# A change to a kernel

A Trainium2 kernel in Tile for eight cores. Each change is traced through the code before it is run; then its result is given, and at the end why.

## The inputs

From the reference program:

~~~python
D_MODEL = 1024
BATCH = 1
SEQ = 512
DEPTH = 1
GRID_W = 64
CTX_LEN = 256
EPS = 1e-6
N_MOD = 6
SSD_HEADS = 16
SSD_HEAD_DIM = 64
SSD_INNER = SSD_HEADS * SSD_HEAD_DIM
SSD_GROUPS = 2
SSD_REP = SSD_HEADS // SSD_GROUPS
SSD_STATE = 128
SSD_CONV = 5
SSD_CHUNK = 128
SSD_XBC = SSD_INNER + 2 * SSD_GROUPS * SSD_STATE
CONV_DIM = 768
CONV_WIDTH = 31
POOL_DIM = 768
POOL_WINDOWS = (2, 4, 8, 16)
POOL_GROUPS = len(POOL_WINDOWS)
POOL_GROUP_DIM = POOL_DIM // POOL_GROUPS
POOL_OUT_DIM = D_MODEL // POOL_GROUPS
N_BRANCH = 3
FFN_HIDDEN = -(-(8 * D_MODEL) // (3 * 256)) * 256
IN_WIDTHS = (SSD_INNER, SSD_XBC, 2 * SSD_HEADS, 2 * CONV_DIM, POOL_DIM, N_BRANCH * D_MODEL)
IN_DIM = sum(IN_WIDTHS)
SPLIT_POINTS = tuple(int(v) for v in np.cumsum(IN_WIDTHS)[:-1])
kernel_name = 'hybrid_ssd_conformer_pool_dit_block'
_first_inputs = setup_float32
~~~

The reference program's inputs, by name, type and shape, before any split over the cores:

~~~text
x: bfloat16 [1, 512, 1024]
c: bfloat16 [1, 1024]
ctx: bfloat16 [1, 256, 1024]
c_ctx: bfloat16 [1024]
w_ada: bfloat16 [1, 1024, 6144]
b_ada: bfloat16 [1, 6144]
norm1_g: bfloat16 [1, 1024]
norm2_g: bfloat16 [1, 1024]
w_in: bfloat16 [1, 1024, 7968]
ssd_conv_w: bfloat16 [1, 5, 1536]
ssd_conv_b: bfloat16 [1, 1536]
ssd_a_log: bfloat16 [1, 2, 16]
ssd_dt_bias: bfloat16 [1, 2, 16]
ssd_d: bfloat16 [1, 16]
ssd_norm_g: bfloat16 [1, 1024]
ssd_w_out: bfloat16 [1, 1024, 1024]
cv_dw_w: bfloat16 [1, 31, 768]
cv_dw_b: bfloat16 [1, 768]
cv_ln_g: bfloat16 [1, 768]
cv_ln_b: bfloat16 [1, 768]
cv_w_out: bfloat16 [1, 768, 1024]
pool_w: bfloat16 [1, 4, 192, 256]
pool_scale: bfloat16 [1, 1024]
w_out: bfloat16 [1, 1024, 1024]
ffn_w_gate: bfloat16 [1, 1024, 2816]
ffn_w_up: bfloat16 [1, 1024, 2816]
ffn_w_down: bfloat16 [1, 2816, 1024]
final_g: bfloat16 [1024]
~~~

## The kernel

This version passes the check below. Parts that the changes do not touch are left out, as marked.

~~~python
import numpy as np
import ml_dtypes
from concourse import mybir
import concourse.bass as bass
BF = mybir.dt.bfloat16
F32 = mybir.dt.float32
AF = mybir.ActivationFunctionType
ALU = mybir.AluOpType
ALL = ("core_a", "core_b", "hbm")
WORLD = [list(range(8))]
EPS = 1e-6
C_BC, C_B0, C_A, C_B1, C_XS, C_DT, C_Z, C_POOL, C_G, NCOL = 0, 64, 128, 224, 256, 384, 416, 544, 736, 1120
def input_shard_spec():
    return {
        "x": (None, ALL, None),
        "ctx": (None, ALL, None),
        "c": (None, ALL),
        "c_ctx": (ALL,),
        "w_ada": (None, ALL, None),
        "ssd_w_out": (None, None, ALL),
        "cv_dw_w": (None, None, ALL),
        "cv_dw_b": (None, ALL),
# ... lines 23 to 33 left out
def _consts():
# ... lines 35 to 50 left out
    id4 = np.tile(np.eye(32, dtype=np.float32), (4, 1))
    cbf = np.concatenate([ident, id4, ph, blk, np.ones((128, 2), np.float32), np.tile(maskf, (1, 4)), np.tile(maskb, (1, 4)),
# ... lines 53 to 59 left out
        lo, hi = w // 2, w - 1 - w // 2
# ... lines 61 to 68 left out
def kernel(tc, ins, outs):
    nc = tc.nc
    V, S, P, T = nc.vector, nc.scalar, nc.gpsimd, nc.tensor
    X = mybir.AxisListType.X
# ... lines 73 to 79 left out
    ET = mybir.EngineType
    with tc.sbuf_pool(name="sb", bufs=1) as sb, tc.psum_pool(name="ps", bufs=6) as pp, tc.psum_pool(name="ps2", bufs=1) as pp2, \
# ... lines 82 to 86 left out
        def st(shape, dt=BF, name=None):
            return sb.tile(list(shape), dt, name=name, tag=share.get(name, name))
        def bank(shape, dt=F32):
            return pp.tile(list(shape), dt, tag="bank", name="bank")
        def gather(dst, src, pattern, stream, **kw):
            with tc.collective(replica_groups=WORLD, shared_outs=[dst], sems=1, stream=stream) as cc:
                inc = cc.remote_dma_broadcast_einops(dst, src, remote_sem=cc.sems[0], repeat=pattern, **kw)
                cc.wait_inc(cc.sems[0], inc, acquire=[dst])
        def after(ins_, dep):
            tc.add_manual_dep(ins_.ins, dep.ins.name,
                              mybir.DependencyInfo(mybir.DependencyClass.Sync, mybir.DependencyReason.DATA), reason="order")
        nrs = [0]
        def rsqrt(dst, v):
            nrs[0] += 1
            shp = list(v.shape)
            hi = st(shp, mybir.dt.int32, name=f"nri{nrs[0]}")
            V.tensor_scalar(hi[:], v.bitcast(mybir.dt.int32), 1, None, op0=ALU.logical_shift_right)
            yi = st(shp, mybir.dt.int32, name=f"nry{nrs[0]}")
            V.tensor_scalar(yi[:], hi[:], -1, 0x5F3759DF, op0=ALU.mult, op1=ALU.add)
            y = yi[:].bitcast(F32)
            t = st(shp, F32, name=f"nrt{nrs[0]}")
            for it in range(2):
                V.tensor_tensor(t[:], y, y, op=ALU.mult)
                V.scalar_tensor_tensor(t[:], t[:], -0.5, v, op0=ALU.mult, op1=ALU.mult)
                o = dst if it == 1 else y
                V.scalar_tensor_tensor(o, t[:], 1.5, y, op0=ALU.add, op1=ALU.mult)
        dmy = st([1, 4], F32, name="dmy")
        dmo = st([1, 4], F32, name="dmo")
        epst = st([128, 1], F32, name="epst")
        V.memset(epst[:], EPS)
        V.memset(dmy[:], 1.0)
        def table(func):
            S.activation(dmo[:], dmy[:], func)
        xin = st([96, 1024], name="xin")
# ... lines 121 to 129 left out
        S.dma_start(out=cc2[:, 0:1], in_=ins["c"].rearrange("o p -> p o"))
        nc.sync.dma_start(out=xin[64:96, :], in_=ins["ctx"][0])
        S.dma_start(out=cc2[:, 1:2], in_=ins["c_ctx"].rearrange("(p o) -> p o", o=1))
        S.dma_start(out=cbf[:, 0:168], in_=d_cbf[:, 0:168])
# ... lines 134 to 138 left out
        def wload(col, n, expr):
            return nc.sync.dma_start(out=win[:, :, col:col + n], in_=wsrc[:, :, bass.ds(expr, n)])
# ... lines 141 to 189 left out
        id32 = c32[:, 0:128]
# ... lines 191 to 205 left out
        for i_ in range(2):
            V.tensor_scalar(xn[:, 512 * i_:512 * i_ + 512], xin[:, 512 * i_:512 * i_ + 512], rs1[:], None, op0=ALU.mult)
        wzp = bank([128, 512])
        for _ in range(5):
# ... lines 210 to 228 left out
        for _ in range(3):
# ... lines 230 to 242 left out
        def wcv_build(eng, b):
            eng.tensor_tensor(wcv[:, b], id4.unsqueeze(1).unsqueeze(1).to_broadcast([128, 9, 4, 32]),
                              tab[:, b, :].rearrange("p (s q) -> p s q", q=4)[:, :, ::-1].unsqueeze(3).to_broadcast([128, 9, 4, 32]), op=ALU.mult)
# ... lines 246 to 250 left out
        for _ in range(7):
# ... lines 252 to 275 left out
        KO = (0, 2, 1, 4, 3, 6, 5, 7)
# ... lines 277 to 281 left out
        nc.sync.dma_start(out=c32[:], in_=d_c32[:, :])
        def proj(c0, m, lo, n):
            ps = bank([128, 512])
            for i, k in enumerate(KO):
                T.matmul(ps[0:m, 0:n], lhsT=win[:, k, c0:c0 + m], rhs=hT[:, k, lo:lo + n], start=(i == 0), stop=(i == 7))
            return ps
# ... lines 288 to 299 left out
        def dt_mm(j):
            for i, k in enumerate(KO):
                T.matmul(dps[:, j, :], lhsT=hT[:, k, 128 * j:128 * j + 128], rhs=win[:, k, C_DT:C_DT + 32], start=(i == 0), stop=(i == 7))
# ... lines 303 to 407 left out
        cbs = {}
        def decay_sel(j):
            cbs[j] = bank([128, 4, 128])
            T.matmul(cbs[j][:].rearrange("p c t -> p (c t)"), lhsT=cbf[0:12, 1192 + 128 * j:1192 + 128 * j + 128], rhs=rows[:], start=True, stop=True)
            S.activation(ec[:, j, :], cbs[j][:].rearrange("p c t -> p (c t)"), AF.Exp)
        def decay_exp(j):
            for c in range(4):
                T.matmul(cbs[j][:, c, :], lhsT=rows[:, 128 * c:128 * c + 128], rhs=nsel[:, 128 * j:128 * j + 128], start=False, stop=True, skip_group_check=True)
            T.matmul(cbs[j][:].rearrange("p c t -> p (c t)"), lhsT=ident, rhs=(maskf4 if j < 2 else maskb4), start=False, stop=True, skip_group_check=True)
            S.activation(gl[:, j].rearrange("p c t -> p (c t)"), cbs[j][:].rearrange("p c t -> p (c t)"), AF.Exp)
        def cd_mul(e, j):
            e.tensor_tensor(cd[:, j, :], ec[:, j, :], bcal[:, 2 + j % 2, 0:512], op=ALU.mult)
        def gl_mul(j):
            return V.tensor_tensor(gl[:, j].rearrange("p c t -> p (c t)"), gl[:, j].rearrange("p c t -> p (c t)"), gsb[:, j % 2, :], op=ALU.mult)
# ... lines 422 to 428 left out
        xs = st([128, 768], name="xs")
# ... lines 430 to 458 left out
        for c in range(6):
            T.transpose(xtp[:, c, :], xs[:, 128 * c:128 * c + 128], ident)
        xw = st([128, 6, 2, 2, 64], name="xw")
        xdt = st([128, 2, 4, 2, 64], name="xdt")
        for d in range(2):
            V.tensor_tensor(xw[:, :, :, d, :], xtp[:].rearrange("p c (g i) -> p c g i", g=2),
                            wdt[:, :, 2 * d:2 * d + 2].unsqueeze(3).to_broadcast([128, 6, 2, 64]), op=ALU.mult)
        decay_exp(0)
        decay_exp(1)
        btx = bank([128, 2, 2, 128], BF)
        for g in range(2):
            for c in range(2):
                T.transpose(btx[:, g, c, :], bcal[:, g, 128 * (4 + c):128 * (4 + c) + 128], ident)
        S.copy(btok[:, :, 4:6, :], btx[:])
        gl_mul(0)
        gl_mul(1)
        ps_a = proj(C_A, 128, 0, 512)
        xt = st([128, 6, 2, 64], name="xt")
        S.copy(xt[:].rearrange("p c g i -> p c (g i)"), xtp[:])
        S.activation(thb[64:96, :], ps_a[96:128, :], AF.Tanh, scale=0.5)
        u = st([96, 512], name="u")
        V.scalar_tensor_tensor(u[:], thb[:], 1.0, ps_a[0:96, :], op0=ALU.add, op1=ALU.mult)
        cd_mul(P, 1)
        def uq_copy(e, b, q):
            src = u[32 * b:32 * b + 32, :].rearrange("c (r t q) -> c q r t", r=8, q=4)[:, q]
            (e.copy if e is S else e.tensor_copy)(uq[32 * q:32 * q + 32, b, :, 4:20], src)
        for b in range(3):
            uq_copy(P, b, 2)
            uq_copy(P, b, 3)
            uq_copy(V, b, 0)
            uq_copy(S if b == 2 else V, b, 1)
        for d in range(2):
            P.tensor_tensor(xdt[:, d], xt[:, 0:4], dt[:, 0:4, 2 * d:2 * d + 2].unsqueeze(3).to_broadcast([128, 4, 2, 64]), op=ALU.mult)
        decay_sel(2)
        s_ctx = bank([128, 2, 4, 64])
        s_lat = pp2.tile([128, 2, 8, 64], F32, tag="slat", name="slat")
        for g in range(2):
            for c in range(2):
                T.matmul(s_ctx[:, g, c:4 - c:3 - 2 * c, :], lhsT=btok[:, g, 4 + c, :], rhs=xw[:, 4 + c, g], start=True, stop=True)
        for g in range(2):
            for c in range(4):
                T.matmul(s_lat[:, g, c:8 - c:7 - 2 * c, :], lhsT=btok[:, g, c, :], rhs=xw[:, c, g], start=True, stop=True)
        decay_sel(3)
        decay_exp(2)
        decay_exp(3)
        ps_z = proj(C_Z, 128, 0, 512)
        thz = st([128, 512], name="thz")
        S.activation(thz[:], ps_z[:], AF.Tanh, scale=0.5)
        table(AF.Sqrt)
        zs = st([128, 512], name="zs")
        uc = st([128, 3, 128], name="uc")
# ... lines 510 to 540 left out
        ysta = st([128, 8, 8], F32, name="ysta")
        def y_mm(h):
            yps = bank([128, 256])
            lo = 256 * h
            T.matmul(yps[:], lhsT=ddg[:], rhs=xs[:, lo:lo + 256], start=True, stop=True)
            for c in (2 * h, 2 * h + 1):
                for g in range(2):
                    o = yps[64 * g:64 * g + 64, 128 * (c - 2 * h):128 * (c - 2 * h) + 128]
                    for d in range(2):
                        j = 2 * d + g
                        T.matmul(o, lhsT=xdt[:, d, c, g, :], rhs=gl[:, j, c, :], start=False, stop=True, skip_group_check=True)
                        T.matmul(o, lhsT=prev[:, (c if d == 0 else 3 - c), g, d, :], rhs=cd[:, j, 128 * c:128 * c + 128], start=False, stop=True,
                                 skip_group_check=True)
            V.tensor_tensor(yz[:, lo:lo + 256], yps[:], zs[:, lo:lo + 256], op=ALU.mult)
            S.activation(ysq[:, lo:lo + 256], yz[:, lo:lo + 256], AF.Square)
            return V.tensor_scalar(yg[:, lo:lo + 256], yz[:, lo:lo + 256], vt2[:, 0:1], None, op0=ALU.mult)
        def y_stat(h):
            lo = 256 * h
            ysp = bank([128, 2, 2])
            for c in range(2):
                T.matmul(ysp[:, c, :], lhsT=ysq[:, lo + 128 * c:lo + 128 * c + 128], rhs=blk2, start=True, stop=True)
            V.tensor_copy(yst[:, h], ysp[:])
        def y_send(h):
            gather(yall[h][:], yg[:, 256 * h:256 * h + 256], "R p f -> S p R f", f"y{h}")
        csq = bank([128, 2, 4])
        for i_, t_ in enumerate((uc, ucq)):
            for b in range(3):
                T.matmul(csq[:, i_, :], lhsT=t_[:, b, :], rhs=ph4, start=(b == 0), stop=(b == 2))
        cst = st([128, 8], F32, name="cst")
        V.tensor_copy(cst[:], csq[:].rearrange("p a c -> p (a c)"))
        csta = st([128, 8, 8], F32, name="csta")
        gather(csta[:], cst[:], "R p c -> S p R c", "cst")
        y_mm(0)
        y_send(0)
        y_mm(1)
        y_stat(0)
        y_stat(1)
        gather(ysta[:], yst[:].rearrange("p h c g -> p (h c g)"), "R p c -> S p R c", "ys")
        y_send(1)
        ptok = st([128, 4, 192], name="ptok")
        def pool_in(j2):
            pps = bank([128, 2, 192])
            for j in range(2):
                for k in range(8):
                    T.matmul(pps[:, j, :], lhsT=hT[:, k, 128 * (2 * j2 + j):128 * (2 * j2 + j) + 128], rhs=win[:, k, C_POOL:C_POOL + 192],
                             start=(k == 0), stop=(k == 7))
            return S.copy(ptok[:, 2 * j2:2 * j2 + 2, :], pps[:])
        pool_in(0)
        lst = st([128, 2, 4], F32, name="lst")
        V.tensor_reduce(lst[:].rearrange("p a c -> p (a c)"), csta[:].rearrange("p r c -> p c r"), axis=X, op=ALU.add)
        lv = st([128, 4], F32, name="lv")
        V.tensor_tensor(lv[:], lst[:, 0], lst[:, 0], op=ALU.mult)
        V.scalar_tensor_tensor(lv[:], lst[:, 1], 768.0, lv[:], op0=ALU.mult, op1=ALU.subtract)
        V.tensor_scalar(lv[:], lv[:], 0.0, None, op0=ALU.max)
        S.activation(lv[:], lv[:], AF.Sqrt, bias=epst[:], scale=1.0 / (768.0 * 768.0))
        table(AF.Silu)
        lr = st([128, 4], F32, name="lr")
        V.reciprocal(lr[:], lv[:])
        lre = st([128, 2, 4, 32], F32, name="lre")
        V.scalar_tensor_tensor(lre[:, 1], lst[:, 0].unsqueeze(2).to_broadcast([128, 4, 32]), 1.0 / 768, lr[:].unsqueeze(2).to_broadcast([128, 4, 32]),
                               op0=ALU.mult, op1=ALU.mult)
        V.tensor_copy(lre[:, 0], lr[:].unsqueeze(2).to_broadcast([128, 4, 32]))
        pool_in(1)
        lbp = bank([128, 2, 128])
        for i_ in range(2):
            T.matmul(lbp[:, i_, :], lhsT=lre[:, i_].rearrange("p a c -> p (a c)"), rhs=id32, start=True, stop=True)
        un = st([128, 3, 128], F32, name="un")
        V.tensor_tensor(un[:], uc[:], lbp[:, 0:1, :].to_broadcast([128, 3, 128]), op=ALU.mult)
        V.tensor_tensor(un[:], un[:], lbp[:, 1:2, :].to_broadcast([128, 3, 128]), op=ALU.subtract)
        usp = st([128, 3, 128], name="usp")
        us = st([96, 512], name="us")
        for b in range(3):
            S.activation(usp[:, b, :], un[:, b, :], AF.Silu, bias=vt2[:, 9 + b:10 + b], scale=vt2[:, 6 + b:7 + b])
            for q in range(4):
                e = S if q == 3 else V
                (e.copy if e is S else e.tensor_copy)(us[32 * b:32 * b + 32, :].rearrange("c (t q) -> c q t", q=4)[:, q], usp[32 * q:32 * q + 32, b, :])
        uall = st([96, 8, 512], name="uall")
        gather(uall[:], us[:], "R p f -> S p R f", "u")
        mp2 = bank([128, 32])
        for j in range(32):
            T.matmul(mp2[:, j:j + 1], lhsT=wada[:, 2048 + 128 * j:2176 + 128 * j], rhs=sc[:, 0:1], start=True, stop=True)
        mst2 = st([128, 32], F32, name="mst2")
        V.tensor_copy(mst2[:], mp2[:])
        mpa2 = st([128, 8, 32], F32, name="mpa2")
        gather(mpa2[:], mst2[:], "R p c -> S p R c", "mods2")
        thg = st([128, 3, 512], name="thg")
        mg = st([128, 3, 512], name="mg")
        rb = st([128, 512], name="rb")
        yre = st([128, 2, 2, 2, 64], F32, name="yre")
        yr = st([128, 2, 2, 2], F32, name="yr")
        mgs = st([128, 512], name="mgs")
        mga = [st([128, 8, 256], name=f"mga{h}") for h in range(2)]
        def gate(h, b):
            ps = proj(C_G + 128 * b, 128, 256 * h, 256)
            return S.activation(thg[:, b, 256 * h:256 * h + 256], ps[:, 0:256], AF.Tanh, scale=0.5)
        pT = st([96, 2, 512], name="pT")
        def pool_mix(h):
            lo = 256 * h
            for i_ in range(2):
                ppp = bank([128, 256])
                for c in range(4):
                    T.matmul(ppp[0:96, :], lhsT=ptok[:, c, 96 * i_:96 * i_ + 96], rhs=pm[:, c, lo:lo + 256], start=(c == 0), stop=(c == 3))
                V.tensor_tensor(pT[:, i_, lo:lo + 256].rearrange("p (r t) -> p r t", t=64), ppp[0:96, :].rearrange("p (r t) -> p r t", t=64),
                                pcb[0:96, 4 * h:4 * h + 4].unsqueeze(2).to_broadcast([96, 4, 64]), op=ALU.mult)
        def pool_out(h):
            lo = 256 * h
            ypp = bank([128, 256])
            for i_ in range(2):
                T.matmul(ypp[:], lhsT=wpo[:, i_, :], rhs=pT[:, i_, lo:lo + 256], start=(i_ == 0), stop=(i_ == 1))
            V.scalar_tensor_tensor(mg[:, 2, lo:lo + 256], thg[:, 2, lo:lo + 256], 1.0, ypp[:], op0=ALU.add, op1=ALU.mult)
            V.tensor_scalar(mg[:, 2, lo:lo + 256], mg[:, 2, lo:lo + 256], vt2[:, 1:2], None, op0=ALU.mult)
        def y_norm():
            V.tensor_reduce(yr[:].rearrange("p h c g -> p (h c g)"), ysta[:].rearrange("p r c -> p c r"), axis=X, op=ALU.add)
            yv = st([128, 8], F32, name="yv")
            V.tensor_scalar(yv[:], yr[:].rearrange("p h c g -> p (h c g)"), 1.0 / 2048, EPS, op0=ALU.mult, op1=ALU.add)
            yrr = st([128, 8], F32, name="yrr")
            rsqrt(yrr[:], yv[:])
            V.tensor_scalar(yre[:], yrr[:].rearrange("p (h c g) -> p h c g", h=2, c=2).unsqueeze(4).to_broadcast([128, 2, 2, 2, 64]), 0.5, None, op0=ALU.mult)
        def y_norm2(h):
            lo = 256 * h
            rbp = bank([128, 256])
            for c in range(2):
                T.matmul(rbp[:, 128 * c:128 * c + 128], lhsT=yre[:, h, c].rearrange("p g i -> p (g i)"), rhs=id32, start=True, stop=True)
            S.copy(rb[:, lo:lo + 256], rbp[:])
            for k in range(8):
                e = P if h == 0 and k in (2, 5) else V
                e.tensor_tensor(yall[h][:, k, :], yall[h][:, k, :], rb[:, lo:lo + 256], op=ALU.mult)
        def out_proj(h):
            lo = 256 * h
            ysso = bank([128, 256])
            for i, k in enumerate((0, 1, 3, 2, 4, 6, 7, 5)):
                T.matmul(ysso[:], lhsT=wso[:, k, :], rhs=yall[h][:, k, :], start=(i == 0), stop=(i == 7))
            V.scalar_tensor_tensor(mg[:, 0, lo:lo + 256], thg[:, 0, lo:lo + 256], 1.0, ysso[:], op0=ALU.add, op1=ALU.mult)
            V.tensor_tensor(mg[:, 2, lo:lo + 256], mg[:, 2, lo:lo + 256], mg[:, 0, lo:lo + 256], op=ALU.add)
            yco = bank([128, 256])
            for k in range(8):
                T.matmul(yco[:], lhsT=wco[:, k, :], rhs=uall[:, k, lo:lo + 256], start=(k == 0), stop=(k == 7))
            V.scalar_tensor_tensor(mg[:, 1, lo:lo + 256], thg[:, 1, lo:lo + 256], 1.0, yco[:], op0=ALU.add, op1=ALU.mult)
            V.tensor_tensor(mgs[:, lo:lo + 256], mg[:, 1, lo:lo + 256], mg[:, 2, lo:lo + 256], op=ALU.add)
            gather(mga[h][:], mgs[:, lo:lo + 256], "R p f -> S p R f", f"m{h}")
        y_norm()
        gate(0, 1)
        g02 = gate(0, 2)
        wg = st([128, 8, 352], name="wg")
        after(nc.sync.dma_start(out=wg[:], in_=ins["ffn_w_gate"][0].rearrange("(k p) n -> p k n", p=128)), g02)
        gate(0, 0)
        pool_mix(0)
        y_norm2(0)
        pool_out(0)
        out_proj(0)
        mo = st([128, 4, 8], F32, name="mo")
        V.tensor_reduce(mo[:].rearrange("p m k -> p (m k)"), mpa2[:].rearrange("p r c -> p c r"), axis=X, op=ALU.add)
        V.tensor_tensor(mo[:], mo[:], vt[:, 16:48].rearrange("p (m k) -> p m k", m=4), op=ALU.add)
        sh2 = st([128, 8], name="sh2")
        V.tensor_copy(sh2[:], mo[:, 1, :])
        V.scalar_tensor_tensor(mo[:, 2, :], mo[:, 2, :], 1.0, vt[:, 56:64], op0=ALU.add, op1=ALU.mult)
        mow8 = st([128, 4, 8], F32, name="mow8")
        V.tensor_tensor(mow8[:], mo[:], oh[:].unsqueeze(1).to_broadcast([128, 4, 8]), op=ALU.mult)
        mow = st([128, 4], F32, name="mow")
        V.tensor_reduce(mow[:], mow8[:], axis=X, op=ALU.add)
        V.tensor_scalar(mow[:, 0:1], mow[:, 0:1], 0.5, None, op0=ALU.mult)
        x1 = st([128, 512], F32, name="x1")
        x1s = st([128, 512], name="x1s")
        x1q = st([128, 512], name="x1q")
        xst = st([128, 2, 2], F32, name="xst")
        x1a = [st([128, 8, 256], name=f"x1a{h}") for h in range(2)]
        xsta = [st([128, 8, 2], F32, name=f"xsta{h}") for h in range(2)]
        def x1_mm(h):
            lo = 256 * h
            wops = bank([128, 256])
            for k in range(8):
                T.matmul(wops[:], lhsT=wo[:, k, :], rhs=mga[h][:, k, :], start=(k == 0), stop=(k == 7))
            V.scalar_tensor_tensor(x1[:, lo:lo + 256], wops[:], mow[:, 0:1], xres[:, lo:lo + 256], op0=ALU.mult, op1=ALU.add)
            S.activation(x1q[:, lo:lo + 256], x1[:, lo:lo + 256], AF.Square)
            V.tensor_scalar(x1s[:, lo:lo + 256], x1[:, lo:lo + 256], mow[:, 2:3], None, op0=ALU.mult)
        def x1_send(h):
            lo = 256 * h
            xsp2 = bank([128, 2])
            for c in range(2):
                T.matmul(xsp2[:, c:c + 1], lhsT=x1q[:, lo + 128 * c:lo + 128 * c + 128], rhs=ones1, start=True, stop=True)
            V.tensor_copy(xst[:, h], xsp2[:])
            gather(xsta[h][:], xst[:, h], "R p c -> S p R c", f"xs{h}")
            gather(x1a[h][:], x1s[:, lo:lo + 256], "R p f -> S p R f", f"x{h}")
        TG = ((0, 256), (256, 128), (384, 128))
        hid = st([128, 3, 512], name="hid")
        sg = st([128, 3, 512], name="sg")
        r2b = st([128, 512], name="r2b")
        hida = [st([128, 3, 8, n], name=f"hida{t}") for t, (_, n) in enumerate(TG)]
        fb = st([128, 6], F32, name="fb")
        def ffn_bias():
            fbp = bank([128, 6])
            for q in range(6):
                w = wg if q < 3 else wu
                t0, m = 128 * (q % 3), (96 if q % 3 == 2 else 128)
                for k in range(8):
                    T.matmul(fbp[0:m, q:q + 1], lhsT=w[:, k, t0:t0 + m], rhs=sh2[:, k:k + 1], start=(k == 0), stop=(k == 7))
            for q0 in (0, 3):
                V.tensor_copy(fb[:, q0:q0 + 2], fbp[:, q0:q0 + 2])
                V.tensor_copy(fb[0:96, q0 + 2:q0 + 3], fbp[0:96, q0 + 2:q0 + 3])
        r2s = {}
        def ffn_norm_a(h):
            v = st([128, 2], F32, name=f"v2{h}")
            V.tensor_reduce(v[:], xsta[h][:].rearrange("p r c -> p c r"), axis=X, op=ALU.add)
            r2s[h] = st([128, 2], F32, name=f"r2{h}")
            if h == 0:
                S.activation(v[:], v[:], AF.Sqrt, bias=epst[:], scale=1.0 / 1024)
                table(AF.Silu)
                V.reciprocal(r2s[h][:], v[:])
            else:
                V.tensor_scalar(v[:], v[:], 1.0 / 1024, EPS, op0=ALU.mult, op1=ALU.add)
                rsqrt(r2s[h][:], v[:])
        def ffn_norm_b(h):
            lo = 256 * h
            r2p = bank([128, 256])
            for c in range(2):
                T.matmul(r2p[:, 128 * c:128 * c + 128], lhsT=r2s[h][:, c:c + 1].to_broadcast([128, 128]), rhs=id32, start=True, stop=True)
            V.tensor_copy(r2b[:, lo:lo + 256], r2p[:])
            for k in range(8):
                V.tensor_tensor(x1a[h][:, k, :], x1a[h][:, k, :], r2b[:, lo:lo + 256], op=ALU.mult)
        def xcols(t, k):
            lo, n = TG[t]
            return x1a[lo // 256][:, k, lo % 256:lo % 256 + n]
        def ffn_g(t, q):
            lo, n = TG[t]
            t0, m = 128 * q, (96 if q == 2 else 128)
            gp = bank([128, n])
            for k in range(8):
                T.matmul(gp[0:m, :], lhsT=wg[:, k, t0:t0 + m], rhs=xcols(t, k), start=(k == 0), stop=(k == 7))
            S.activation(sg[0:m, q, lo:lo + n], gp[0:m, :], AF.Silu, bias=fb[0:m, q:q + 1])
        def ffn_u(t, q):
            lo, n = TG[t]
            t0, m = 128 * q, (96 if q == 2 else 128)
            up_ = bank([128, n])
            for k in range(8):
                T.matmul(up_[0:m, :], lhsT=wu[:, k, t0:t0 + m], rhs=xcols(t, k), start=(k == 0), stop=(k == 7))
            V.scalar_tensor_tensor(hid[0:m, q, lo:lo + n], up_[0:m, :], fb[0:m, 3 + q:4 + q], sg[0:m, q, lo:lo + n], op0=ALU.add, op1=ALU.mult)
            if t == 0:
                gather(hida[t][0:m, q], hid[0:m, q, lo:lo + n], "R p f -> S p R f", f"h{t}{q}")
            elif q == 1:
                gather(hida[t][:, 0:2], hid[:, 0:2, lo:lo + n], "R p q f -> S p q R f", f"h{t}{q}")
            elif q == 2:
                gather(hida[t][0:m, q], hid[0:m, q, lo:lo + n], "R p f -> S p R f", f"h{t}{q}")
        def ffn_q(t, q):
            ffn_g(t, q)
            ffn_u(t, q)
        x2 = st([128, 512], F32, name="x2")
        x2q = st([128, 512], name="x2q")
        x2g = st([128, 512], name="x2g")
        fst = st([128, 4], F32, name="fst")
        x2t = st([128, 4, 128], name="x2t")
        fall = [st([128, n // 128, 1024], name=f"fall{t}") for t, (_, n) in enumerate(TG)]
        fsta = [st([128, 8, n // 128], F32, name=f"fsta{t}") for t, (_, n) in enumerate(TG)]
        fo = st([128, 4, 1024], name="fo")
        dps_ = {}
        def down(t, q):
            lo, n = TG[t]
            m = 96 if q == 2 else 128
            if q == 0:
                dps_[t] = pp2.tile([128, n], F32, tag="slat", name="down") if t == 0 else bank([128, n])
            for k in range(8):
                T.matmul(dps_[t][:], lhsT=wd[0:m, q, k, :], rhs=hida[t][0:m, q, k, :], start=(q == 0 and k == 0), stop=(q == 2 and k == 7))
        def fin(t):
            lo, n = TG[t]
            V.scalar_tensor_tensor(x2[:, lo:lo + n], dps_[t][:], mow[:, 3:4], x1[:, lo:lo + n], op0=ALU.mult, op1=ALU.add)
            S.activation(x2q[:, lo:lo + n], x2[:, lo:lo + n], AF.Square)
            V.tensor_scalar(x2g[:, lo:lo + n], x2[:, lo:lo + n], vt2[:, 2:3], None, op0=ALU.mult)
        def fin_send(t):
            lo, n = TG[t]
            c0, c1 = lo // 128, (lo + n) // 128
            fsp = bank([128, 2])
            ptf = bank([128, 2, 128], BF)
            for c in range(c0, c1):
                T.transpose(ptf[:, c - c0, :], x2g[:, 128 * c:128 * c + 128], ident)
            for c in range(c0, c1):
                T.matmul(fsp[:, c - c0:c - c0 + 1], lhsT=x2q[:, 128 * c:128 * c + 128], rhs=ones1, start=True, stop=True)
            V.tensor_copy(x2t[:, c0:c1], ptf[:, 0:c1 - c0])
            S.copy(fst[:, c0:c1], fsp[:, 0:c1 - c0])
            gather(fsta[t][:], fst[:, c0:c1], "R p c -> S p R c", f"fs{t}")
            gather(fall[t][:], x2t[:, c0:c1], "R p j c -> S p j (R c)", f"f{t}")
        def store(t):
            lo, n = TG[t]
            c0, c1 = lo // 128, (lo + n) // 128
            r3 = st([128, c1 - c0], F32, name=f"r3{t}")
            V.tensor_reduce(r3[:], fsta[t][:].rearrange("p r c -> p c r"), axis=X, op=ALU.add)
            S.activation(r3[:], r3[:], AF.Sqrt, bias=epst[:], scale=1.0 / 1024)
            V.reciprocal(r3[:], r3[:])
            for c in range(c0, c1):
                S.mul(fo[:, c, 640:1024], fall[t][:, c - c0, 640:1024], r3[:, c - c0:c - c0 + 1])
                V.tensor_scalar(fo[:, c, 0:640], fall[t][:, c - c0, 0:640], r3[:, c - c0:c - c0 + 1], None, op0=ALU.mult)
                nc.sync.dma_start(out=out[128 * c:128 * c + 128, :], in_=fo[:, c, :])
        g11 = gate(1, 1)
        wu = st([128, 8, 352], name="wu")
        after(nc.sync.dma_start(out=wu[:], in_=ins["ffn_w_up"][0].rearrange("(k p) n -> p k n", p=128)), g11)
        gate(1, 2)
        pxc = bank([128, 512], BF)
        for r in range(8):
            T.transpose(pxc[:, 64 * r:64 * r + 64], xr[:, r, :], ident[0:64, 0:64])
        xres = st([128, 512], name="xres")
        S.copy(xres[:], pxc[:])
        g10 = gate(1, 0)
        wd = st([128, 3, 8, 128], name="wd")
        wdsrc = ins["ffn_w_down"][0].rearrange("(r h) n -> h r n", h=352)
        for q in range(3):
            m = 96 if q == 2 else 128
            after(nc.sync.dma_start(out=wd[0:m, q], in_=wdsrc[128 * q:128 * q + m]), g10)
        table(AF.Sqrt)
        x1_mm(0)
        x1_send(0)
        pool_mix(1)
        y_norm2(1)
        pool_out(1)
        out_proj(1)
        ffn_bias()
        ffn_norm_a(0)
        ffn_norm_b(0)
        ffn_q(0, 0)
        x1_mm(1)
        ffn_g(0, 1)
        x1_send(1)
        ffn_u(0, 1)
        ffn_norm_a(1)
        ffn_q(0, 2)
        ffn_norm_b(1)
        ffn_q(1, 0)
        ffn_q(1, 1)
        down(0, 0)
        ffn_q(1, 2)
        down(0, 1)
        ffn_q(2, 0)
        ffn_q(2, 1)
        down(0, 2)
        fin(0)
        ffn_g(2, 2)
        table(AF.Sqrt)
        ffn_u(2, 2)
        fin_send(0)
        for q in range(3):
            down(1, q)
        fin(1)
# ... lines 880 to 888 left out
~~~

## The check

Each version is built for the chip and then run in the instruction-level simulator with its race detector on. The run must end, and the outputs must be finite and agree with the reference within bounds. A version can fail by a data race, a semaphore race, a deadlock, NaN or inf, wrong values, a read of memory that it has not written, or a refusal by the build. The simulator fills memory that was never written with NaN and refuses most reads of bytes that still belong to an earlier tile. Tile gives a tile its slot at its first write; tiles of one tag take their slots in the order in which the code first writes them, while other ready work may be reordered; a deadlock over slots is found when the kernel is built. The race detector takes semaphore waits and drains, with what follows from them, as order. Queue order serves between TensorE's matmuls and transposes, except in the row-tile case below; on another engine it does not order a compute instruction's write after an earlier compute instruction's read, whatever the distance. It also counts as data races, when nothing orders them, two engines on one PSUM bank and 32-partition quadrant, reads included; two matmuls from different row tiles of one tiling mode into one bank and quadrant; and two Pool instructions in which different Q7 cores both read or both write the same 16 partitions, the cores being counted from each operand's start partition. A wait on an engine's compute instruction covers its earlier compute instructions. Most reads of SBUF or PSUM bytes last written under another tensor's name are refused, padding included.

## Change 1, to the kernel above

~~~diff
--- before.py
+++ after.py
@@ -96,20 +96,28 @@
             tc.add_manual_dep(ins_.ins, dep.ins.name,
                               mybir.DependencyInfo(mybir.DependencyClass.Sync, mybir.DependencyReason.DATA), reason="order")
         nrs = [0]
-        def rsqrt(dst, v):
+        def rsqrt_steps(dst, v):
             nrs[0] += 1
             shp = list(v.shape)
             hi = st(shp, mybir.dt.int32, name=f"nri{nrs[0]}")
             V.tensor_scalar(hi[:], v.bitcast(mybir.dt.int32), 1, None, op0=ALU.logical_shift_right)
+            yield
             yi = st(shp, mybir.dt.int32, name=f"nry{nrs[0]}")
             V.tensor_scalar(yi[:], hi[:], -1, 0x5F3759DF, op0=ALU.mult, op1=ALU.add)
+            yield
             y = yi[:].bitcast(F32)
             t = st(shp, F32, name=f"nrt{nrs[0]}")
             for it in range(2):
                 V.tensor_tensor(t[:], y, y, op=ALU.mult)
+                yield
                 V.scalar_tensor_tensor(t[:], t[:], -0.5, v, op0=ALU.mult, op1=ALU.mult)
+                yield
                 o = dst if it == 1 else y
                 V.scalar_tensor_tensor(o, t[:], 1.5, y, op0=ALU.add, op1=ALU.mult)
+                yield
+        def rsqrt(dst, v):
+            for _ in rsqrt_steps(dst, v):
+                pass
         dmy = st([1, 4], F32, name="dmy")
         dmo = st([1, 4], F32, name="dmo")
         epst = st([128, 1], F32, name="epst")
@@ -465,11 +473,13 @@
                             wdt[:, :, 2 * d:2 * d + 2].unsqueeze(3).to_broadcast([128, 6, 2, 64]), op=ALU.mult)
         decay_exp(0)
         decay_exp(1)
+        decay_sel(2)
         btx = bank([128, 2, 2, 128], BF)
         for g in range(2):
             for c in range(2):
                 T.transpose(btx[:, g, c, :], bcal[:, g, 128 * (4 + c):128 * (4 + c) + 128], ident)
         S.copy(btok[:, :, 4:6, :], btx[:])
+        decay_sel(3)
         gl_mul(0)
         gl_mul(1)
         ps_a = proj(C_A, 128, 0, 512)
@@ -489,7 +499,6 @@
             uq_copy(S if b == 2 else V, b, 1)
         for d in range(2):
             P.tensor_tensor(xdt[:, d], xt[:, 0:4], dt[:, 0:4, 2 * d:2 * d + 2].unsqueeze(3).to_broadcast([128, 4, 2, 64]), op=ALU.mult)
-        decay_sel(2)
         s_ctx = bank([128, 2, 4, 64])
         s_lat = pp2.tile([128, 2, 8, 64], F32, tag="slat", name="slat")
         for g in range(2):
@@ -498,7 +507,6 @@
         for g in range(2):
             for c in range(4):
                 T.matmul(s_lat[:, g, c:8 - c:7 - 2 * c, :], lhsT=btok[:, g, c, :], rhs=xw[:, c, g], start=True, stop=True)
-        decay_sel(3)
         decay_exp(2)
         decay_exp(3)
         ps_z = proj(C_Z, 128, 0, 512)
@@ -573,6 +581,14 @@
         y_mm(0)
         y_send(0)
         y_mm(1)
+        lst = st([128, 2, 4], F32, name="lst")
+        V.tensor_reduce(lst[:].rearrange("p a c -> p (a c)"), csta[:].rearrange("p r c -> p c r"), axis=X, op=ALU.add)
+        lv = st([128, 4], F32, name="lv")
+        V.tensor_tensor(lv[:], lst[:, 0], lst[:, 0], op=ALU.mult)
+        V.scalar_tensor_tensor(lv[:], lst[:, 1], 768.0, lv[:], op0=ALU.mult, op1=ALU.subtract)
+        V.tensor_scalar(lv[:], lv[:], 0.0, None, op0=ALU.max)
+        S.activation(lv[:], lv[:], AF.Sqrt, bias=epst[:], scale=1.0 / (768.0 * 768.0))
+        table(AF.Silu)
         y_stat(0)
         y_stat(1)
         gather(ysta[:], yst[:].rearrange("p h c g -> p (h c g)"), "R p c -> S p R c", "ys")
@@ -586,14 +602,6 @@
                              start=(k == 0), stop=(k == 7))
             return S.copy(ptok[:, 2 * j2:2 * j2 + 2, :], pps[:])
         pool_in(0)
-        lst = st([128, 2, 4], F32, name="lst")
-        V.tensor_reduce(lst[:].rearrange("p a c -> p (a c)"), csta[:].rearrange("p r c -> p c r"), axis=X, op=ALU.add)
-        lv = st([128, 4], F32, name="lv")
-        V.tensor_tensor(lv[:], lst[:, 0], lst[:, 0], op=ALU.mult)
-        V.scalar_tensor_tensor(lv[:], lst[:, 1], 768.0, lv[:], op0=ALU.mult, op1=ALU.subtract)
-        V.tensor_scalar(lv[:], lv[:], 0.0, None, op0=ALU.max)
-        S.activation(lv[:], lv[:], AF.Sqrt, bias=epst[:], scale=1.0 / (768.0 * 768.0))
-        table(AF.Silu)
         lr = st([128, 4], F32, name="lr")
         V.reciprocal(lr[:], lv[:])
         lre = st([128, 2, 4, 32], F32, name="lre")
@@ -604,18 +612,39 @@
         lbp = bank([128, 2, 128])
         for i_ in range(2):
             T.matmul(lbp[:, i_, :], lhsT=lre[:, i_].rearrange("p a c -> p (a c)"), rhs=id32, start=True, stop=True)
+        yre = st([128, 2, 2, 2, 64], F32, name="yre")
+        yr = st([128, 2, 2, 2], F32, name="yr")
+        def y_norm():
+            V.tensor_reduce(yr[:].rearrange("p h c g -> p (h c g)"), ysta[:].rearrange("p r c -> p c r"), axis=X, op=ALU.add)
+            yield
+            yv = st([128, 8], F32, name="yv")
+            V.tensor_scalar(yv[:], yr[:].rearrange("p h c g -> p (h c g)"), 1.0 / 2048, EPS, op0=ALU.mult, op1=ALU.add)
+            yield
+            yrr = st([128, 8], F32, name="yrr")
+            yield from rsqrt_steps(yrr[:], yv[:])
+            V.tensor_scalar(yre[:], yrr[:].rearrange("p (h c g) -> p h c g", h=2, c=2).unsqueeze(4).to_broadcast([128, 2, 2, 2, 64]), 0.5, None, op0=ALU.mult)
         un = st([128, 3, 128], F32, name="un")
         V.tensor_tensor(un[:], uc[:], lbp[:, 0:1, :].to_broadcast([128, 3, 128]), op=ALU.mult)
         V.tensor_tensor(un[:], un[:], lbp[:, 1:2, :].to_broadcast([128, 3, 128]), op=ALU.subtract)
+        yn = y_norm()
+        for _ in range(4):
+            next(yn, None)
         usp = st([128, 3, 128], name="usp")
         us = st([96, 512], name="us")
+        usl = None
         for b in range(3):
             S.activation(usp[:, b, :], un[:, b, :], AF.Silu, bias=vt2[:, 9 + b:10 + b], scale=vt2[:, 6 + b:7 + b])
             for q in range(4):
                 e = S if q == 3 else V
-                (e.copy if e is S else e.tensor_copy)(us[32 * b:32 * b + 32, :].rearrange("c (t q) -> c q t", q=4)[:, q], usp[32 * q:32 * q + 32, b, :])
+                i_ = (e.copy if e is S else e.tensor_copy)(us[32 * b:32 * b + 32, :].rearrange("c (t q) -> c q t", q=4)[:, q], usp[32 * q:32 * q + 32, b, :])
+                next(yn, None)
+                usl = i_ if e is V else usl
+        for _ in yn:
+            pass
         uall = st([96, 8, 512], name="uall")
         gather(uall[:], us[:], "R p f -> S p R f", "u")
+        wg = st([128, 8, 352], name="wg")
+        after(nc.sync.dma_start(out=wg[:], in_=ins["ffn_w_gate"][0].rearrange("(k p) n -> p k n", p=128)), usl)
         mp2 = bank([128, 32])
         for j in range(32):
             T.matmul(mp2[:, j:j + 1], lhsT=wada[:, 2048 + 128 * j:2176 + 128 * j], rhs=sc[:, 0:1], start=True, stop=True)
@@ -626,8 +655,6 @@
         thg = st([128, 3, 512], name="thg")
         mg = st([128, 3, 512], name="mg")
         rb = st([128, 512], name="rb")
-        yre = st([128, 2, 2, 2, 64], F32, name="yre")
-        yr = st([128, 2, 2, 2], F32, name="yr")
         mgs = st([128, 512], name="mgs")
         mga = [st([128, 8, 256], name=f"mga{h}") for h in range(2)]
         def gate(h, b):
@@ -649,13 +676,6 @@
                 T.matmul(ypp[:], lhsT=wpo[:, i_, :], rhs=pT[:, i_, lo:lo + 256], start=(i_ == 0), stop=(i_ == 1))
             V.scalar_tensor_tensor(mg[:, 2, lo:lo + 256], thg[:, 2, lo:lo + 256], 1.0, ypp[:], op0=ALU.add, op1=ALU.mult)
             V.tensor_scalar(mg[:, 2, lo:lo + 256], mg[:, 2, lo:lo + 256], vt2[:, 1:2], None, op0=ALU.mult)
-        def y_norm():
-            V.tensor_reduce(yr[:].rearrange("p h c g -> p (h c g)"), ysta[:].rearrange("p r c -> p c r"), axis=X, op=ALU.add)
-            yv = st([128, 8], F32, name="yv")
-            V.tensor_scalar(yv[:], yr[:].rearrange("p h c g -> p (h c g)"), 1.0 / 2048, EPS, op0=ALU.mult, op1=ALU.add)
-            yrr = st([128, 8], F32, name="yrr")
-            rsqrt(yrr[:], yv[:])
-            V.tensor_scalar(yre[:], yrr[:].rearrange("p (h c g) -> p h c g", h=2, c=2).unsqueeze(4).to_broadcast([128, 2, 2, 2, 64]), 0.5, None, op0=ALU.mult)
         def y_norm2(h):
             lo = 256 * h
             rbp = bank([128, 256])
@@ -676,18 +696,18 @@
             for k in range(8):
                 T.matmul(yco[:], lhsT=wco[:, k, :], rhs=uall[:, k, lo:lo + 256], start=(k == 0), stop=(k == 7))
             V.scalar_tensor_tensor(mg[:, 1, lo:lo + 256], thg[:, 1, lo:lo + 256], 1.0, yco[:], op0=ALU.add, op1=ALU.mult)
-            V.tensor_tensor(mgs[:, lo:lo + 256], mg[:, 1, lo:lo + 256], mg[:, 2, lo:lo + 256], op=ALU.add)
+            i_ = V.tensor_tensor(mgs[:, lo:lo + 256], mg[:, 1, lo:lo + 256], mg[:, 2, lo:lo + 256], op=ALU.add)
             gather(mga[h][:], mgs[:, lo:lo + 256], "R p f -> S p R f", f"m{h}")
-        y_norm()
+            return i_
         gate(0, 1)
         g02 = gate(0, 2)
-        wg = st([128, 8, 352], name="wg")
-        after(nc.sync.dma_start(out=wg[:], in_=ins["ffn_w_gate"][0].rearrange("(k p) n -> p k n", p=128)), g02)
         gate(0, 0)
         pool_mix(0)
         y_norm2(0)
         pool_out(0)
-        out_proj(0)
+        ms0 = out_proj(0)
+        wu = st([128, 8, 352], name="wu")
+        after(nc.sync.dma_start(out=wu[:], in_=ins["ffn_w_up"][0].rearrange("(k p) n -> p k n", p=128)), ms0)
         mo = st([128, 4, 8], F32, name="mo")
         V.tensor_reduce(mo[:].rearrange("p m k -> p (m k)"), mpa2[:].rearrange("p r c -> p c r"), axis=X, op=ALU.add)
         V.tensor_tensor(mo[:], mo[:], vt[:, 16:48].rearrange("p (m k) -> p m k", m=4), op=ALU.add)
@@ -700,11 +720,9 @@
         V.tensor_reduce(mow[:], mow8[:], axis=X, op=ALU.add)
         V.tensor_scalar(mow[:, 0:1], mow[:, 0:1], 0.5, None, op0=ALU.mult)
         x1 = st([128, 512], F32, name="x1")
-        x1s = st([128, 512], name="x1s")
+        x1s = st([128, 2, 130], F32, name="x1s")
         x1q = st([128, 512], name="x1q")
-        xst = st([128, 2, 2], F32, name="xst")
-        x1a = [st([128, 8, 256], name=f"x1a{h}") for h in range(2)]
-        xsta = [st([128, 8, 2], F32, name=f"xsta{h}") for h in range(2)]
+        x1a = [st([128, 8, 130], F32, name=f"x1a{h}") for h in range(2)]
         def x1_mm(h):
             lo = 256 * h
             wops = bank([128, 256])
@@ -712,15 +730,15 @@
                 T.matmul(wops[:], lhsT=wo[:, k, :], rhs=mga[h][:, k, :], start=(k == 0), stop=(k == 7))
             V.scalar_tensor_tensor(x1[:, lo:lo + 256], wops[:], mow[:, 0:1], xres[:, lo:lo + 256], op0=ALU.mult, op1=ALU.add)
             S.activation(x1q[:, lo:lo + 256], x1[:, lo:lo + 256], AF.Square)
-            V.tensor_scalar(x1s[:, lo:lo + 256], x1[:, lo:lo + 256], mow[:, 2:3], None, op0=ALU.mult)
+            V.tensor_scalar(x1s[:, h, 0:128].bitcast(BF), x1[:, lo:lo + 256], mow[:, 2:3], None, op0=ALU.mult)
         def x1_send(h):
             lo = 256 * h
             xsp2 = bank([128, 2])
             for c in range(2):
                 T.matmul(xsp2[:, c:c + 1], lhsT=x1q[:, lo + 128 * c:lo + 128 * c + 128], rhs=ones1, start=True, stop=True)
-            V.tensor_copy(xst[:, h], xsp2[:])
-            gather(xsta[h][:], xst[:, h], "R p c -> S p R c", f"xs{h}")
-            gather(x1a[h][:], x1s[:, lo:lo + 256], "R p f -> S p R f", f"x{h}")
+            i_ = V.tensor_copy(x1s[:, h, 128:130], xsp2[:])
+            gather(x1a[h][:], x1s[:, h], "R p f -> S p R f", f"x{h}")
+            return i_
         TG = ((0, 256), (256, 128), (384, 128))
         hid = st([128, 3, 512], name="hid")
         sg = st([128, 3, 512], name="sg")
@@ -738,42 +756,56 @@
                 V.tensor_copy(fb[:, q0:q0 + 2], fbp[:, q0:q0 + 2])
                 V.tensor_copy(fb[0:96, q0 + 2:q0 + 3], fbp[0:96, q0 + 2:q0 + 3])
         r2s = {}
-        def ffn_norm_a(h):
+        ra_ins = [None]
+        def ffn_norm(h):
             v = st([128, 2], F32, name=f"v2{h}")
-            V.tensor_reduce(v[:], xsta[h][:].rearrange("p r c -> p c r"), axis=X, op=ALU.add)
-            r2s[h] = st([128, 2], F32, name=f"r2{h}")
+            V.tensor_reduce(v[:], x1a[h][:, :, 128:130].rearrange("p r c -> p c r"), axis=X, op=ALU.add)
+            r2s = st([128, 2], F32, name=f"r2{h}")
             if h == 0:
                 S.activation(v[:], v[:], AF.Sqrt, bias=epst[:], scale=1.0 / 1024)
                 table(AF.Silu)
-                V.reciprocal(r2s[h][:], v[:])
+                V.reciprocal(r2s[:], v[:])
             else:
                 V.tensor_scalar(v[:], v[:], 1.0 / 1024, EPS, op0=ALU.mult, op1=ALU.add)
-                rsqrt(r2s[h][:], v[:])
-        def ffn_norm_b(h):
+                rsqrt(r2s[:], v[:])
+            return r2s
+        def ffn_spread(h, r2s):
             lo = 256 * h
             r2p = bank([128, 256])
             for c in range(2):
-                T.matmul(r2p[:, 128 * c:128 * c + 128], lhsT=r2s[h][:, c:c + 1].to_broadcast([128, 128]), rhs=id32, start=True, stop=True)
-            V.tensor_copy(r2b[:, lo:lo + 256], r2p[:])
-            for k in range(8):
-                V.tensor_tensor(x1a[h][:, k, :], x1a[h][:, k, :], r2b[:, lo:lo + 256], op=ALU.mult)
+                T.matmul(r2p[:, 128 * c:128 * c + 128], lhsT=r2s[:, c:c + 1].to_broadcast([128, 128]), rhs=id32, start=True, stop=True)
+            ra_ins[0] = V.tensor_copy(r2b[:, lo:lo + 256], r2p[:])
         def xcols(t, k):
             lo, n = TG[t]
-            return x1a[lo // 256][:, k, lo % 256:lo % 256 + n]
+            return x1a[lo // 256][:, k, lo % 256 // 2:(lo % 256 + n) // 2].bitcast(BF)
+        gbuf = [st([128, 256], name=f"gbuf{i_}") for i_ in range(2)]
+        ubuf = [st([128, 256], name=f"ubuf{i_}") for i_ in range(2)]
+        gps_ = {}
+        ups_ = {}
         def ffn_g(t, q):
             lo, n = TG[t]
             t0, m = 128 * q, (96 if q == 2 else 128)
-            gp = bank([128, n])
+            gps_[t, q] = bank([128, n])
             for k in range(8):
-                T.matmul(gp[0:m, :], lhsT=wg[:, k, t0:t0 + m], rhs=xcols(t, k), start=(k == 0), stop=(k == 7))
-            S.activation(sg[0:m, q, lo:lo + n], gp[0:m, :], AF.Silu, bias=fb[0:m, q:q + 1])
+                T.matmul(gps_[t, q][0:m, :], lhsT=wg[:, k, t0:t0 + m], rhs=xcols(t, k), start=(k == 0), stop=(k == 7))
         def ffn_u(t, q):
             lo, n = TG[t]
             t0, m = 128 * q, (96 if q == 2 else 128)
-            up_ = bank([128, n])
+            ups_[t, q] = bank([128, n])
             for k in range(8):
-                T.matmul(up_[0:m, :], lhsT=wu[:, k, t0:t0 + m], rhs=xcols(t, k), start=(k == 0), stop=(k == 7))
-            V.scalar_tensor_tensor(hid[0:m, q, lo:lo + n], up_[0:m, :], fb[0:m, 3 + q:4 + q], sg[0:m, q, lo:lo + n], op0=ALU.add, op1=ALU.mult)
+                T.matmul(ups_[t, q][0:m, :], lhsT=wu[:, k, t0:t0 + m], rhs=xcols(t, k), start=(k == 0), stop=(k == 7))
+        def ffn_ga(t, q):
+            lo, n = TG[t]
+            m = 96 if q == 2 else 128
+            gb = gbuf[(3 * t + q) % 2]
+            V.tensor_tensor(gb[0:m, 0:n], gps_[t, q][0:m, :], r2b[0:m, lo:lo + n], op=ALU.mult)
+            S.activation(sg[0:m, q, lo:lo + n], gb[0:m, 0:n], AF.Silu, bias=fb[0:m, q:q + 1])
+        def ffn_ua(t, q):
+            lo, n = TG[t]
+            m = 96 if q == 2 else 128
+            ub = ubuf[(3 * t + q) % 2]
+            V.tensor_tensor(ub[0:m, 0:n], ups_[t, q][0:m, :], r2b[0:m, lo:lo + n], op=ALU.mult)
+            V.scalar_tensor_tensor(hid[0:m, q, lo:lo + n], ub[0:m, 0:n], fb[0:m, 3 + q:4 + q], sg[0:m, q, lo:lo + n], op0=ALU.add, op1=ALU.mult)
             if t == 0:
                 gather(hida[t][0:m, q], hid[0:m, q, lo:lo + n], "R p f -> S p R f", f"h{t}{q}")
             elif q == 1:
@@ -782,14 +814,14 @@
                 gather(hida[t][0:m, q], hid[0:m, q, lo:lo + n], "R p f -> S p R f", f"h{t}{q}")
         def ffn_q(t, q):
             ffn_g(t, q)
+            ffn_ga(t, q)
             ffn_u(t, q)
+            ffn_ua(t, q)
         x2 = st([128, 512], F32, name="x2")
         x2q = st([128, 512], name="x2q")
         x2g = st([128, 512], name="x2g")
-        fst = st([128, 4], F32, name="fst")
-        x2t = st([128, 4, 128], name="x2t")
-        fall = [st([128, n // 128, 1024], name=f"fall{t}") for t, (_, n) in enumerate(TG)]
-        fsta = [st([128, 8, n // 128], F32, name=f"fsta{t}") for t, (_, n) in enumerate(TG)]
+        x2t = st([128, 4, 65], F32, name="x2t")
+        fall = [st([128, n // 128, 8, 65], F32, name=f"fall{t}") for t, (_, n) in enumerate(TG)]
         fo = st([128, 4, 1024], name="fo")
         dps_ = {}
         def down(t, q):
@@ -813,55 +845,64 @@
                 T.transpose(ptf[:, c - c0, :], x2g[:, 128 * c:128 * c + 128], ident)
             for c in range(c0, c1):
                 T.matmul(fsp[:, c - c0:c - c0 + 1], lhsT=x2q[:, 128 * c:128 * c + 128], rhs=ones1, start=True, stop=True)
-            V.tensor_copy(x2t[:, c0:c1], ptf[:, 0:c1 - c0])
-            S.copy(fst[:, c0:c1], fsp[:, 0:c1 - c0])
-            gather(fsta[t][:], fst[:, c0:c1], "R p c -> S p R c", f"fs{t}")
-            gather(fall[t][:], x2t[:, c0:c1], "R p j c -> S p j (R c)", f"f{t}")
+            V.tensor_copy(x2t[:, c0:c1, 0:64].bitcast(BF), ptf[:, 0:c1 - c0])
+            S.copy(x2t[:, c0:c1, 64:65], fsp[:, 0:c1 - c0].unsqueeze(2))
+            gather(fall[t][:], x2t[:, c0:c1], "R p j c -> S p j R c", f"f{t}")
         def store(t):
             lo, n = TG[t]
             c0, c1 = lo // 128, (lo + n) // 128
             r3 = st([128, c1 - c0], F32, name=f"r3{t}")
-            V.tensor_reduce(r3[:], fsta[t][:].rearrange("p r c -> p c r"), axis=X, op=ALU.add)
+            V.tensor_reduce(r3[:], fall[t][:, :, :, 64:65].rearrange("p j r c -> p j (r c)"), axis=X, op=ALU.add)
             S.activation(r3[:], r3[:], AF.Sqrt, bias=epst[:], scale=1.0 / 1024)
             V.reciprocal(r3[:], r3[:])
             for c in range(c0, c1):
-                S.mul(fo[:, c, 640:1024], fall[t][:, c - c0, 640:1024], r3[:, c - c0:c - c0 + 1])
-                V.tensor_scalar(fo[:, c, 0:640], fall[t][:, c - c0, 0:640], r3[:, c - c0:c - c0 + 1], None, op0=ALU.mult)
+                S.mul(fo[:, c, 640:1024].rearrange("p (r n) -> p r n", r=3), fall[t][:, c - c0, 5:8, 0:64].bitcast(BF), r3[:, c - c0:c - c0 + 1])
+                V.tensor_scalar(fo[:, c, 0:640].rearrange("p (r n) -> p r n", r=5), fall[t][:, c - c0, 0:5, 0:64].bitcast(BF), r3[:, c - c0:c - c0 + 1], None, op0=ALU.mult)
                 nc.sync.dma_start(out=out[128 * c:128 * c + 128, :], in_=fo[:, c, :])
-        g11 = gate(1, 1)
-        wu = st([128, 8, 352], name="wu")
-        after(nc.sync.dma_start(out=wu[:], in_=ins["ffn_w_up"][0].rearrange("(k p) n -> p k n", p=128)), g11)
+        wd = st([128, 3, 8, 128], name="wd")
+        wdsrc = ins["ffn_w_down"][0].rearrange("(r h) n -> h r n", h=352)
+        def load_wd(q, dep):
+            m = 96 if q == 2 else 128
+            after(nc.sync.dma_start(out=wd[0:m, q], in_=wdsrc[128 * q:128 * q + m]), dep)
+        gate(1, 1)
         gate(1, 2)
         pxc = bank([128, 512], BF)
         for r in range(8):
             T.transpose(pxc[:, 64 * r:64 * r + 64], xr[:, r, :], ident[0:64, 0:64])
         xres = st([128, 512], name="xres")
         S.copy(xres[:], pxc[:])
-        g10 = gate(1, 0)
-        wd = st([128, 3, 8, 128], name="wd")
-        wdsrc = ins["ffn_w_down"][0].rearrange("(r h) n -> h r n", h=352)
-        for q in range(3):
-            m = 96 if q == 2 else 128
-            after(nc.sync.dma_start(out=wd[0:m, q], in_=wdsrc[128 * q:128 * q + m]), g10)
+        gate(1, 0)
+        x1_mm(0)
         table(AF.Sqrt)
-        x1_mm(0)
         x1_send(0)
         pool_mix(1)
         y_norm2(1)
         pool_out(1)
-        out_proj(1)
+        load_wd(0, out_proj(1))
         ffn_bias()
-        ffn_norm_a(0)
-        ffn_norm_b(0)
-        ffn_q(0, 0)
+        ffn_g(0, 0)
+        ra = ffn_norm(0)
+        ffn_u(0, 0)
+        ffn_spread(0, ra)
+        ffn_ga(0, 0)
+        ffn_g(0, 1)
         x1_mm(1)
-        ffn_g(0, 1)
-        x1_send(1)
+        ffn_ua(0, 0)
+        ffn_ga(0, 1)
+        load_wd(1, x1_send(1))
         ffn_u(0, 1)
-        ffn_norm_a(1)
-        ffn_q(0, 2)
-        ffn_norm_b(1)
-        ffn_q(1, 0)
+        ffn_ua(0, 1)
+        ffn_g(0, 2)
+        ffn_ga(0, 2)
+        ra = ffn_norm(1)
+        ffn_u(0, 2)
+        ffn_ua(0, 2)
+        ffn_g(1, 0)
+        ffn_spread(1, ra)
+        ffn_ga(1, 0)
+        load_wd(2, ra_ins[0])
+        ffn_u(1, 0)
+        ffn_ua(1, 0)
         ffn_q(1, 1)
         down(0, 0)
         ffn_q(1, 2)
@@ -871,8 +912,10 @@
         down(0, 2)
         fin(0)
         ffn_g(2, 2)
+        ffn_ga(2, 2)
         table(AF.Sqrt)
         ffn_u(2, 2)
+        ffn_ua(2, 2)
         fin_send(0)
         for q in range(3):
             down(1, q)
~~~

### Trace

1. Hunks in order.
 - `rsqrt` becomes the generator `rsqrt_steps` plus a draining wrapper; tiles `nri/nry/nrt`.
 - `decay_sel(2)` and `decay_sel(3)` move up; two tiles of tag `bank`, and `ec[:, 2]`, `ec[:, 3]`.
 - The `lst`/`lv` block moves before `y_stat`.
 - `y_norm` becomes a generator interleaved with the `us` copies; `yre`, `yr` move up.
 - The `wg` load moves up behind `usl`; the `wu` load now hangs on `ms0`.
 - `x1s` is `[128, 2, 130]` F32 with statistics in 128:130; `x1a` is `[128, 8, 130]` F32; `xst`, `xsta` and one gather per half go.
 - `r2b` is applied to PSUM results through `gbuf`/`ubuf`, and `ffn_g`/`ffn_u` are split from `ffn_ga`/`ffn_ua`.
 - `x2t` and `fall` get 65 F32 words per row, the last a statistic; `fst`, `fsta` and their gathers go.
 - `wd` is loaded in three parts behind new dependencies, and the call order of the tail changes.

2. Does every step of the generator run? `y_norm` yields after the reduce (1) and `yv` (2); then `rsqrt_steps` yields after `hi` (3), `yi` (4), and six times in the two iterations (5 to 10). Four `next` calls reach `yi`. The loop makes 12 more: calls 5 to 10 finish the square root, call 11 writes `yre` and ends, call 12 returns the default. `for _ in yn: pass` finds nothing left. The order inside the chain is unchanged, and `yre` precedes its reader `y_norm2(0)`. The plain `rsqrt` drains the generator, so `ffn_norm(1)` gets all steps. The counter `nrs` is raised in the same order, so names do not repeat.

3. Does the early V reduce of `ysta` block a peer? V waits for `ysta`; each core issues its `ys` gather before that, from `yst`, whose V copies come after the `csta` reduce. `csta` is sent before either. Every wait is on a gather that comes earlier in all cores' code. `un`, `usp` and `us` feed only the later `u` gather. No cycle is formed.

4. Six `bank` slots around the decay move. Written in order: `cbs[0]`, `cbs[1]`, (`decay_exp(0)`, `(1)`), `cbs[2]`, `btx`, `cbs[3]`, `ps_a`, `s_ctx`, `ps_z`. `cbs[0]` and `cbs[1]` end with the Exp into `gl`, before `cbs[2]` in code. Where `xtp` comes from is left out; counted as a bank, it ends with `S.copy(xt…)` and the `xw` ops. At `ps_a` the printed live tiles are `xtp`, `cbs[2]`, `btx`, `cbs[3]`, `ps_a`: five. `btx` ends at `S.copy(btok…)`. At `s_ctx`, `xtp` and `ps_a` have readers that need no later bank, so they drain. `cbs[2]` and `cbs[3]` end in `decay_exp(2)`, `(3)`, which need no new bank before them except `s_ctx`. The printed tiles fit even with one more hidden live bank.

5. Do the accumulation bits of `cbs[2]` survive until `decay_exp(2)`? The first matmul has `start=True` and covers all 512 columns, a whole bank. The Trainium skill's PSUM page says that another `first_mm` in that bank and quadrant clears the bits, and that a PE transpose of 1- or 2-byte elements there does too. The tile stays live, so no other group gets this bank, and the later `start=False` matmuls add as before. The Exp read in `decay_sel` lies between them on a tracked tile. `rows` already served `decay_sel(0)` and `(1)`.

6. The `lst` block: `csta` is gathered above it; `epst` is old. `lv` is written by Sqrt and then read by `V.reciprocal(lr…)`. `table(AF.Silu)` now precedes `pool_in`'s copies; the ScalarE page says copy is in every set. Fine.

7. `wg`, `wu`, `wd` loads. `usl` ends as the V copy of b=2, q=2, an instruction object. `ms0` is the returned `mgs` add. `load_wd(0, out_proj(1))`, `load_wd(1, x1_send(1))` and `load_wd(2, ra_ins[0])` get V instructions as well, the last being the `r2b` copy of half 1. First readers: `ffn_bias` for `wg` and `wu`, `down(0, 0)` for `wd`; all come later, and rows 0:96 of q=2 are what `down` reads. None of the V dependencies needs a weight from its own or a later load: `x1_send(1)` needs `mga[1]` and `wo`; `ffn_spread(1)` needs `x1a[1]`. The map `share` is left out, so a shared slot for `wg` cannot be checked; a shared slot would make the DMA wait for the old tile's readers, such as `wada` in `mp2`, which do not need `wg`.

8. `x1s` bytes: `x1s[:, h, 0:128].bitcast(BF)` is 256 bf16, matching `x1[:, lo:lo + 256]`. Words 128 and 129 come from `xsp2`. All 130 words are written before the gather of `x1s[:, h]`, whose pattern gives `[128, 8, 130]`. `ffn_norm` reads `[:, :, 128:130]` as p c r, reducing 8 ranks to `[128, 2]`.

9. `xcols`: t=0 gives words 0:128, so 256 bf16; t=1 gives 0:64; t=2 gives 64:128. These match columns 0, 256 and 384 of the token axis. The data keeps the tile's own name, so no foreign bytes are read.

10. Is the algebra kept? Before, each token column was scaled by `r2b`, then the matmul, then `fb`. Now the matmul runs unscaled and `gb = gps * r2b[0:m, lo:lo + n]`, then the bias. `lhsT=r2s[:, c:c+1]` broadcast against `id32` puts r2 of token n in every row, so the scale factors out. `fb` is still added after scaling. Each half's `ffn_spread` precedes its first `ffn_ga`; t=1 and t=2 both use half 1.

11. `gbuf[(3t+q)%2]`: alternates 0,1,0,1,0,1,0,1,0. Each V write follows the S read two calls back, on a tracked tile. `ub` is written and read by V in turn. Each tensor op has one PSUM input, legal by the PSUM page; all operands start at partition 0.

12. Banks in the tail: `gps00`, `ups00`, `r2p`, `gps01`, `wops` are five before `ffn_ua(0, 0)`; `xsp2` is the sixth. `gps00` and `r2p` are freed by `ffn_spread` and `ffn_ga(0, 0)`, which need only `ffn_norm(0)`. `ffn_g(1, 0)` later holds one while `r2p` of half 1 is made. No ring.

13. `x2t`: V writes words 0:64 as 128 bf16, S writes word 64, disjoint; both precede the gather of `[128, n/128, 65]`. `fall[t]` is `[128, n/128, 8, 65]`, matching S p j R c. In `store`, ranks 5:8 give 3×128 = 384 columns and 0:5 give 640, the old order R·128+c. `r3` reduces word 64 over 8 ranks. Merging `(r c)` with c of size 1 and r stepping 65 words is a sensible view; whether the builder accepts it, and a narrowing `bitcast` on a strided view, is not shown.

14. Space: the four buffers add 2 KiB, packing adds under 300 bytes, and about 290 go. The total cannot be formed.

15. The printed lines show no fault in values, order, banks or initialisation. The riskiest new access is the bf16 view of `x1a` in `xcols`, closed by the fully written `x1s[:, h]` and its single gather. What remains is the unseen slot map, space and the builder's view rules. The version is forecast to pass.

Verdict before the run: it passes the check (chance of passing: 77 in 100).

### Result

The version passed the check.

## Why change 1 passed

A near version produced NaN or inf:

~~~text
concourse.bass_interp.WorkerFailure: Worker process crashed during simulation: 1 (exit code 1), 3 (exit code 1), 5 (exit code 1), 6 (exit code 1)
Worker 1 raised bass_rust.NonfiniteError: x1s_1061 has 2 nan elements, 0.006009615384615385%
(The other workers' errors are in this exception's `raised`, and on stderr.)
~~~

From that version to this one (the hunks that bear on the fault; 3 others are left out):

~~~diff
--- before.py
+++ after.py
@@ -721,7 +721,7 @@
         V.tensor_scalar(mow[:, 0:1], mow[:, 0:1], 0.5, None, op0=ALU.mult)
         x1 = st([128, 512], F32, name="x1")
-        x1s = st([128, 2, 260], name="x1s")
+        x1s = st([128, 2, 130], F32, name="x1s")
         x1q = st([128, 512], name="x1q")
-        x1a = [st([128, 8, 260], name=f"x1a{h}") for h in range(2)]
+        x1a = [st([128, 8, 130], F32, name=f"x1a{h}") for h in range(2)]
         def x1_mm(h):
             lo = 256 * h
@@ -731,5 +731,5 @@
             V.scalar_tensor_tensor(x1[:, lo:lo + 256], wops[:], mow[:, 0:1], xres[:, lo:lo + 256], op0=ALU.mult, op1=ALU.add)
             S.activation(x1q[:, lo:lo + 256], x1[:, lo:lo + 256], AF.Square)
-            V.tensor_scalar(x1s[:, h, 0:256], x1[:, lo:lo + 256], mow[:, 2:3], None, op0=ALU.mult)
+            V.tensor_scalar(x1s[:, h, 0:128].bitcast(BF), x1[:, lo:lo + 256], mow[:, 2:3], None, op0=ALU.mult)
         def x1_send(h):
             lo = 256 * h
@@ -737,5 +737,5 @@
             for c in range(2):
                 T.matmul(xsp2[:, c:c + 1], lhsT=x1q[:, lo + 128 * c:lo + 128 * c + 128], rhs=ones1, start=True, stop=True)
-            i_ = V.tensor_copy(x1s[:, h, 256:260].bitcast(F32), xsp2[:])
+            i_ = V.tensor_copy(x1s[:, h, 128:130], xsp2[:])
             gather(x1a[h][:], x1s[:, h], "R p f -> S p R f", f"x{h}")
             return i_
@@ -821,6 +821,6 @@
         x2q = st([128, 512], name="x2q")
         x2g = st([128, 512], name="x2g")
-        x2t = st([128, 4, 130], name="x2t")
-        fall = [st([128, n // 128, 8, 130], name=f"fall{t}") for t, (_, n) in enumerate(TG)]
+        x2t = st([128, 4, 65], F32, name="x2t")
+        fall = [st([128, n // 128, 8, 65], F32, name=f"fall{t}") for t, (_, n) in enumerate(TG)]
         fo = st([128, 4, 1024], name="fo")
         dps_ = {}
@@ -846,6 +846,6 @@
             for c in range(c0, c1):
                 T.matmul(fsp[:, c - c0:c - c0 + 1], lhsT=x2q[:, 128 * c:128 * c + 128], rhs=ones1, start=True, stop=True)
-            V.tensor_copy(x2t[:, c0:c1, 0:128], ptf[:, 0:c1 - c0])
-            S.copy(x2t[:, c0:c1, 128:130].bitcast(F32), fsp[:, 0:c1 - c0].unsqueeze(2))
+            V.tensor_copy(x2t[:, c0:c1, 0:64].bitcast(BF), ptf[:, 0:c1 - c0])
+            S.copy(x2t[:, c0:c1, 64:65], fsp[:, 0:c1 - c0].unsqueeze(2))
             gather(fall[t][:], x2t[:, c0:c1], "R p j c -> S p j R c", f"f{t}")
         def store(t):
~~~

The packing was the likeliest place to break. The gathers of `x1s[:, h]` carry bf16 data and fp32 statistics in one tile, and the checker tests the elements that a read takes in the dtype of the view it reads through; `x1s[:, h]` takes no bitcast there, so that is the tile's declared dtype. The message shows this: 2 / 0.00006009615 is 33280 elements, which is 128 × 260, the bf16 reading of one half `x1s[:, h]`.

In the near version `x1s` was bf16, with `x1s[:, h, 256:260].bitcast(F32)` holding two fp32 sums. Each sum was then read as two bf16 numbers. The lower half-word is mantissa bits, and any value with eight ones in the exponent place reads as NaN or inf. Likely 2 of the 256 lower halves did so on worker 1. The message names `x1s` and not the instruction.

Here `x1s = st([128, 2, 130], F32, name="x1s")` makes the statistics honest fp32, written by `V.tensor_copy(x1s[:, h, 128:130], xsp2[:])`. The data go in through `x1s[:, h, 0:128].bitcast(BF)`: an fp32 word takes its exponent from its upper bf16, so a pair of finite bf16 is always a finite fp32. `x2t` at 65 F32 words follows the same scheme; its near form was not run that far.

The deciding rule comes from the message. The near version's bytes were sound as data; a chip was not run.

The trace in hindsight. The forecast was right. Steps 8, 9 and 13 decided the layout: all 130 and 65 words are written, and 0:128, 0:64 and 64:128 recount correctly. Step 2 is incomplete: four plus twelve calls make 16, so calls 12 to 16 all return the default.

The trace closed initialisation but never asked how a finiteness test reads mixed words, the risk the near run hit; step 15 credits the full write, which the near version had too.

Step 4 rested on the left-out origin of `xtp`, step 7 on the left-out `share`, step 13 on unshown view rules and step 14 on a total it could not form. The pass settles those for the build and simulator. Step 14's 2 KiB, 288 bytes added and 288 removed recount.

To carry over. When a change packs values of two widths into one tile, read every word in the dtype of each view through which it is read (the tile's declared dtype where the read takes no bitcast) and ask whether it can look like NaN or inf: two finite bf16 form a finite fp32, but the lower half of an fp32 may not be a finite bf16.
